# A change to a kernel

A Trainium2 kernel in Tile. Each change is traced through the code before it is run; then its result is given, and at the end why.

## The inputs

From the reference program:

~~~python
D_MODEL = 1024
BATCH = 1
SEQ = 512
DEPTH = 2
GRID_W = 64
CTX_LEN = 256
CHUNK = 128
A_GROUPS = 4
A_W = D_MODEL // 2
A_GROUP_DIM = A_W // A_GROUPS
B_HEAD_DIM = 64
B_W = D_MODEL // 2
B_HEADS = B_W // B_HEAD_DIM
WIN_H = 8
WIN_W = 16
MIX_IN = 2 * A_W + 3 * B_W
MIX_OUT = A_W + B_W
CONV_K = 31
CONV_W = D_MODEL
FFN = 4 * D_MODEL
N_EVEN = (DEPTH + 1) // 2
N_ODD = DEPTH // 2
EPS = 1e-6
NEG = -1e30
kernel_name = "hybrid_gmlp_natten_conformer_dit"
_drawn_inputs = setup_inputs
def setup_inputs(seed: int = 0) -> dict:
    key = jax.random.key(seed)
    ks = jax.random.split(key, 24)
    f32 = jnp.float32
    nrm = lambda k, shape, s: jax.random.normal(k, shape, f32) * s
    D = D_MODEL
    return {
        "x": nrm(ks[0], (BATCH, SEQ, D), 1.0),
        "c": nrm(ks[1], (BATCH, D), 1.0),
        "ctx": nrm(ks[2], (BATCH, CTX_LEN, D), 1.0),
        "c_ctx": nrm(ks[3], (D,), 1.0),
        "w_mod": nrm(ks[4], (DEPTH, D, 6 * D), 0.5 * D ** -0.5),
        "b_mod": nrm(ks[5], (DEPTH, 6 * D), 0.02),
        "norm_g": 1.0 + nrm(ks[6], (DEPTH, 2, D), 0.05),
        "w_in": nrm(ks[7], (N_EVEN, D, MIX_IN), D ** -0.5),
        "w_out": nrm(ks[8], (N_EVEN, MIX_OUT, D), MIX_OUT ** -0.5),
        "ln_v_g": 1.0 + nrm(ks[9], (N_EVEN, A_W), 0.05),
        "w_sp": nrm(ks[10], (N_EVEN, A_GROUPS, CHUNK, CHUNK), CHUNK ** -0.5),
        "b_sp": 1.0 + nrm(ks[11], (N_EVEN, A_GROUPS, CHUNK), 0.1),
        "rpb": nrm(ks[12], (N_EVEN, B_HEADS, 2 * WIN_H - 1, 2 * WIN_W - 1), 0.1),
        "w_pw1": nrm(ks[13], (N_ODD, D, 2 * CONV_W), D ** -0.5),
        "b_pw1": nrm(ks[14], (N_ODD, 2 * CONV_W), 0.02),
        "w_dw": nrm(ks[15], (N_ODD, CONV_K, CONV_W), CONV_K ** -0.5),
        "b_dw": nrm(ks[16], (N_ODD, CONV_W), 0.02),
        "ln_c_g": 1.0 + nrm(ks[17], (N_ODD, CONV_W), 0.05),
        "ln_c_b": nrm(ks[18], (N_ODD, CONV_W), 0.02),
        "w_pw2": nrm(ks[19], (N_ODD, CONV_W, D), CONV_W ** -0.5),
        "b_pw2": nrm(ks[20], (N_ODD, D), 0.02),
        "w_ff1": nrm(ks[21], (DEPTH, D, FFN), D ** -0.5),
        "w_ff2": nrm(ks[22], (DEPTH, FFN, D), FFN ** -0.5),
        "final_g": 1.0 + nrm(ks[23], (D,), 0.05),
    }
def setup_inputs(seed=0):
    import zlib
    import numpy as np
    out = dict(_drawn_inputs(seed))
    spreads = {}
    factors = {'ctx': 129.424,
     'ln_v_g': 7.194,
     'b_sp': 3.472,
     'rpb': 52.464,
     'b_pw1': 8.0,
     'b_dw': 8.0,
     'ln_c_g': 6.062,
     'ln_c_b': 28.23,
     'b_pw2': 8.0,
     'c_ctx': 8.0}
    for name, (base, spread) in spreads.items():
        noise = np.random.default_rng([zlib.crc32(name.encode()), seed]).standard_normal(out[name].shape)
        drawn = base * np.exp(spread * noise) if base else spread * noise
        out[name] = __import__('jax').numpy.asarray(drawn.astype(out[name].dtype))
    for name, factor in factors.items():
        out[name] = (out[name] * factor).astype(out[name].dtype)
    return out
~~~

## The kernel

This version passes the check below. Parts that the changes do not touch are left out, as marked.

~~~python
import math
from collections import deque
from contextlib import ExitStack
import numpy as np
import concourse.bass as bass
import concourse.tile as tile
from concourse import mybir
from concourse._compat import with_exitstack
F32 = mybir.dt.float32
F32R = mybir.dt.float32r
AF = mybir.ActivationFunctionType
ALU = mybir.AluOpType
AX = mybir.AxisListType
P = 128
D = 1024
KC = D // P
T = 512
TC = 256
H = T // 2
EPS = 1e-6
NEG = -1e30
CONV_K = 31
PAD = CONV_K // 2
VECTOR_CONV = (1, 2, 3)
V_BMOD = 0
V_NG = V_BMOD + 96
V_FG = V_NG + 32
V_LNV = V_FG + 8
V_BPW1 = V_LNV + 4
V_WDW = V_BPW1 + 16
V_BDW = V_WDW + 8 * CONV_K
V_LCG = V_BDW + 8
V_LCB = V_LCG + 8
V_BPW2 = V_LCB + 8
NV = V_BPW2 + 8
C_ID = 0
C_ANTI = C_ID + P
C_HEAD = C_ANTI + P
C_TAP = C_HEAD + 2
C_MASK = C_TAP + 32
NC_ = C_MASK + 3 * 256
KSTART = [0, 8, 24, 32]
KKIND = [0, 1, 1, 2]
SHIFT = [0, -8, -8, -16]
@with_exitstack
def body(ctx: ExitStack, tc: tile.TileContext, I: dict, out: bass.AP):
    nc = tc.nc
    act, dve, pool, pe, sync = nc.scalar, nc.vector, nc.gpsimd, nc.tensor, nc.sync
    ctx.enter_context(tc.manual_schedule())
    cp = ctx.enter_context(tc.tile_pool(name="consts", bufs=1))
    wp = ctx.enter_context(tc.tile_pool(name="weights", bufs=1))
    bp = ctx.enter_context(tc.tile_pool(name="blocks", bufs=1))
    pp = ctx.enter_context(tc.tile_pool(name="psum", bufs=8, space=bass.MemoryType.PSUM))
    uid = [0]
    def nm(s):
        uid[0] += 1
        return f"{s}_{uid[0]}"
    def bank():
        return pp.tile([P, 512], F32, tag="ps", name=nm("ps"))
    def blk(dt=F32, s="b"):
        return bp.tile([P, 512], dt, tag="blk", name=nm(s), bufs=18)
    def slot(dt=F32, cols=512, s="t"):
        return bp.tile([P, cols], dt, tag="tmp", name=nm(s), bufs=6)
    def small(cols=8, s="sm"):
        return bp.tile([P, cols], F32, tag="small", name=nm(s), bufs=24)
    FULL = [(0, T)]
    HALVES = [(0, H), (H, T)]
    def mm3(ps, w, a, first, last):
        pe.matmul(ps, w[0], a[0], start=first, stop=False)
        pe.matmul(ps, w[1], a[0], start=False, stop=False)
        pe.matmul(ps, w[0], a[1], start=False, stop=last)
    def split(hi, lo, src, e=None, el=None):
        (e or act.copy)(hi, src)
        (el or dve).tensor_tensor(lo, src, hi.bitcast(F32), op=ALU.subtract)
    class Pieces:
        def __init__(self, parts):
            self.parts = parts
        def __getitem__(self, at):
            _, k, c = at
            return self.parts[k // 2][:, k % 2, c]
    class Weights:
        def __init__(self, srcs):
            self.srcs = srcs
            self.raws, self.his, self.extra = {}, {}, {}
            self.loaded = self.cut = self.used = self.freed = 0
        def load(self):
            n = self.loaded
            if n >= len(self.srcs):
                return
            self.loaded += 1
            t = wp.tile([P, KC, 256], F32, tag="raw", name=nm("raw"), bufs=2)
            sync.dma_start(t, self.srcs[n].rearrange("p (k c) -> p k c", c=256))
            self.raws[n] = t
        def pieces(self, n=1, el=None):
            for _ in range(n):
                i, q = divmod(self.cut, 4)
                held = sum(t not in self.extra for t in range(self.freed, i))
                if i >= self.loaded or (held > 1 and i not in self.extra):
                    return
                if q == 0:
                    if i in self.extra:
                        parts = self.extra[i]()
                    else:
                        hl = [wp.tile([P, KC, 256], F32R, tag=t, name=nm(t), bufs=2) for t in ("whi", "wlo")]
                        parts = [[t[:, 2 * j : 2 * j + 2, :] for j in range(4)] for t in hl]
                    self.his[i] = tuple(Pieces(t) for t in parts)
                hi, lo = self.his[i]
                e = (dve, pool)[q % 2] if el == "both" else el
                split(hi.parts[q], lo.parts[q], self.raws[i][:, 2 * q : 2 * q + 2, :], el=e)
                self.cut += 1
                if q == 3:
                    del self.raws[i]
                    self.load()
        def use(self):
            i = self.used
            self.used += 1
            while self.cut < 4 * (i + 1):
                before = self.cut
                self.pieces()
                assert self.cut > before
            return self.his.pop(i)
        def free(self):
            self.freed += 1
    ff_srcs = []
    for l in range(2):
        s = [I["w_ff1"][l, i] for i in range(4)]
        for g in range(1, 4):
            f1 = [I["w_ff1"][l, 4 * g + i] for i in range(4)]
            f2 = [I["w_ff2"][l, g - 1, i] for i in range(4)]
            s += [f1[0]] + (f2 + f1[1:] if g < 3 else f2[:3] + f1[1:] + f2[3:])
        ff_srcs.append(s + [I["w_ff2"][l, 3, i] for i in range(4)])
    w_in = I["w_in"]
    W = Weights([w_in[i] for i in (4, 5, 8, 9, 6, 7, 2, 3, 0, 1)] + [I["w_out"][i] for i in range(4)]
                + ff_srcs[0] + [I["w_pw1"][i] for i in range(8)] + [I["w_pw2"][i] for i in range(4)]
                + ff_srcs[1])
    aux = deque()
    def work(us):
        while aux and us > 0:
            queue = aux[0]
            cost, go = queue.popleft()
            go()
            us -= cost
            if not queue:
                aux.popleft()
            elif len(aux) > 1:
                aux[0], aux[1] = aux[1], aux[0]
    def steps(m, w, c, acts, evac, t0=0, t1=T, ks=range(KC), every=2):
        ks = list(ks)
        ps = bank()[:, : t1 - t0]
        for n, k in enumerate(ks):
            mm3(ps, (w[0][:, k, c : c + P], w[1][:, k, c : c + P]),
                (acts[k][0][:, t0:t1], acts[k][1][:, t0:t1]), n == 0, n == len(ks) - 1)
            if n % every == every - 1 and n < len(ks) - 1:
                yield
        evac(m, ps, t0, t1)
        yield
    def run(gen):
        for _ in gen:
            pass
    def together(ms, acts, evac, t0=0, t1=T, ks=range(KC), hook=None):
        ks = list(ks)
        pss = [bank()[:, : t1 - t0] for _ in ms]
        for n, k in enumerate(ks):
            a = acts[k][0][:, t0:t1], acts[k][1][:, t0:t1]
            for (m, w, c), ps in zip(ms, pss):
                pe.matmul(ps, w[0][:, k, c : c + P], a[0], start=n == 0, stop=False)
                pe.matmul(ps, w[1][:, k, c : c + P], a[0], start=False, stop=False)
            for (m, w, c), ps in zip(ms, pss):
                pe.matmul(ps, w[0][:, k, c : c + P], a[1], start=False, stop=n == len(ks) - 1)
            if hook:
                hook(n)
        return [lambda m=m, ps=ps: evac(m, ps, t0, t1) for (m, w, c), ps in zip(ms, pss)]
    def chunk(m, w, c, acts, evac, us, ks=range(KC), t0=0, t1=T, np_=2, el=None):
        ks = list(ks)
        ps = bank()[:, : t1 - t0]
        for n, k in enumerate(ks):
            mm3(ps, (w[0][:, k, c : c + P], w[1][:, k, c : c + P]),
                (acts[k][0][:, t0:t1], acts[k][1][:, t0:t1]), n == 0, n == len(ks) - 1)
        W.pieces(np_, el)
        work(us)
        evac(m, ps, t0, t1)
    ma = ExitStack()
    mpa = ma.enter_context(tc.tile_pool(name="mixer_a", bufs=1))
    def aslot(dt=F32, s="a"):
        return mpa.tile([P, 512], dt, tag="ablk", name=nm(s), bufs=12)
    cc = slot(cols=KC * 32, s="cc").rearrange("p (k m) -> p k m", m=32)
    sync.dma_start(cc, I["cc"])
    x0 = []
    for k in range(KC):
        t = aslot(s="x0")
        x0.append(t)
        sync.dma_start(t, I["xT"][:, k, :])
    st = ExitStack()
    sp = st.enter_context(tc.tile_pool(name="start", bufs=1))
    wmA = []
    def graw():
        return wp.tile([P, 2048], F32, tag="graw", name=nm("graw"), bufs=1)
    def load_wmA(i):
        w = graw() if i == 0 else sp.tile([P, 2048], F32, name=f"wmA{i}")
        sync.dma_start(w, I["wmA"][i])
        wmA.append(w.rearrange("p (k n) -> p k n", k=2))
    vec = cp.tile([P, NV], F32, name="vec")
    sync.dma_start(vec, I["vec"])
    kon = cp.tile([P, NC_], F32, name="kon")
    sync.dma_start(kon[:, :C_MASK], I["kon"][:, :C_MASK])
    for i in range(4):
        load_wmA(i)
    W.load()
    W.load()
    for i in range(4, 8):
        load_wmA(i)
    sync.dma_start(kon[:, C_MASK:], I["kon"][:, C_MASK:])
    ctile = []
    for k in range(0, KC, 2):
        t = aslot(s="ctx")
        sync.dma_start(t.rearrange("p (a b) -> p a b", b=TC), I["ctxT"][:, k : k + 2, :])
        ctile += [t[:, :TC], t[:, TC:]]
    ident = kon[:, C_ID : C_ID + P]
    anti = kon[:, C_ANTI : C_ANTI + P]
    ones = cp.tile([P, P], F32, name="ones")
    pool.memset(ones, 1.0)
    epsc = cp.tile([P, 1], F32, name="epsc")
    pool.memset(epsc, EPS)
    expo = cp.tile([P, 2], F32, name="expo")
    pool.memset(expo, -0.5)
    eps4 = cp.tile([P, 1], F32, name="eps4")
    pool.memset(eps4, 4 * EPS)
    def vcol(base, i, n=1):
        return vec[:, base + i : base + i + n]
    def preload(func):
        act.activation(small(1, "pre"), epsc, func)
    mods = {}
    class SumSq:
        def __init__(self, e=None):
            self.acc = self.late = None
            self.e = e or dve
        def add(self, src, t0, t1):
            if self.acc is None:
                self.acc = blk(s="acc")
                self.done = 0
            if self.done < t1:
                assert self.done == t0
                self.done = t1
                act.activation(self.acc[:, t0:t1], src, AF.Square)
                return
            sq = slot(cols=t1 - t0, s="sq")
            act.activation(sq, src, AF.Square)
            self.flush()
            self.late = sq, t0, t1
        def flush(self):
            if self.late:
                sq, t0, t1 = self.late
                self.e.tensor_tensor(self.acc[:, t0:t1], self.acc[:, t0:t1], sq, op=ALU.add)
                self.late = None
        def total(self, t0, t1):
            self.flush()
            self.ps = bank()[:, : t1 - t0]
            pe.matmul(self.ps, ones, self.acc[:, t0:t1], start=True, stop=True)
        def rstd(self, t0, t1):
            r = slot(cols=t1 - t0, s="rstd")
            act.activation(r, self.ps, AF.Sqrt, bias=epsc, scale=1.0 / D)
            dve.reciprocal(r, r)
            return r
    def gain(norm, s):
        t = small(8, "gs")
        dve.scalar_tensor_tensor(t, s, 1.0, vcol(V_NG, norm * 8, 8), op0=ALU.add, op1=ALU.mult)
        return t
    def modulate(items, r, alt):
        low = None
        for k, (src, gs, sh, hi, lo) in enumerate(items):
            t = slot(cols=src.shape[-1], s="t")
            dve.scalar_tensor_tensor(t, src, gs, r, op0=ALU.mult, op1=ALU.mult)
            if alt(k):
                act.activation(t, t, AF.Identity, bias=sh)
                act.copy(hi, t)
            else:
                act.activation(hi, t, AF.Identity, bias=sh)
            if low:
                low()
            def low(t=t, sh=sh, hi=hi, lo=lo, k=k):
                if alt(k):
                    pool.tensor_tensor(lo, t, hi.bitcast(F32), op=ALU.subtract)
                else:
                    dve.scalar_tensor_tensor(lo, t, sh, hi.bitcast(F32), op0=ALU.add, op1=ALU.subtract)
            yield
        low()
        yield
    def pair(s="h"):
        return blk(F32R, s + "hi"), blk(F32R, s + "lo")
    sc = blk(s="sc")[:, : KC * 32].rearrange("p (k m) -> p k m", m=32)
    act.activation(sc, cc, AF.Silu)
    ss = SumSq()
    for k in range(KC):
        ss.add(x0[k], 0, T)
    ss.total(0, T)
    r0 = ss.rstd(0, T)
    modA, gsA = [], []
    pmod = {}
    def mod_products(f, k0, k1):
        if k0 == 0:
            pmod[f] = bank()[:, :256]
        for k in range(k0, k1):
            for g in range(4):
                pe.matmul(pmod[f][32 * g : 32 * g + 32, :], sc[:, k, :],
                          wmA[4 * f + k // 2][:, k % 2, g * 256 : (g + 1) * 256],
                          start=k == 0, stop=k == KC - 1)
    def mod_columns(f):
        pm = pmod[f]
        ms = slot(cols=256, s="ms")
        act.copy(ms, pm)
        pmt = bank()[:, :256]
        for j in range(2):
            pe.transpose(pmt[:, j * P : (j + 1) * P], ms[:, j * P : (j + 1) * P], ident)
        m = cp.tile([P, 2, 2, 4], F32, name=f"modA{f}")
        gs = cp.tile([P, 2, 4], F32, name=f"gsA{f}")
        bm = vcol(V_BMOD, 0, 16).rearrange("p (s f g j) -> p f s g j", s=2, f=2, g=2)[:, f]
        for v in range(2):
            dve.tensor_tensor(
                m[:, v].rearrange("p s (g j) -> p s g j", g=2),
                pmt.rearrange("p (j s g m) -> p m s g j", j=2, s=2, g=2)[:, v], bm, op=ALU.add)
            dve.scalar_tensor_tensor(gs[:, v, :], m[:, v, 1, :], 1.0, vcol(V_NG, 4 * f, 4),
                                     op0=ALU.add, op1=ALU.mult)
        modA.append(m)
        gsA.append(gs)
    def colA(v, k):
        f, j = divmod(k, 4)
        return gsA[f][:, v, j : j + 1], modA[f][:, v, 0, j : j + 1]
    h = [pair() for _ in range(KC)]
    q0 = [bank() for _ in range(4)]
    def first_products(k0, k1):
        for k in range(k0, k1):
            for n in range(4):
                w, c = wqk[n // 2], (n % 2) * P
                mm3(q0[n], (w[0][:, k, c : c + P], w[1][:, k, c : c + P]), h[k], k == 0, k == KC - 1)
    def first_operand(f):
        return modulate([(x0[k], *colA(0, k), h[k][0], h[k][1]) for k in range(4 * f, 4 * f + 4)], r0,
                        lambda k: False)
    mod_products(0, 0, 8)
    mod_columns(0)
    mod = first_operand(0)
    next(mod)
    W.pieces(1)
    next(mod)
    W.pieces(4)
    run(mod)
    W.pieces(3)
    wqk = {0: W.use(), 1: W.use()}
    first_products(0, 3)
    mod_products(1, 0, 6)
    first_products(3, 4)
    mod_products(1, 6, 8)
    cs = SumSq(pool)
    for k in range(KC):
        cs.add(ctile[k], 0, TC)
    mod_columns(1)
    mod = first_operand(1)
    next(mod)
    cB = cp.tile([P, D], F32, name="cB")
    for i in range(2):
        pb = bank()
        for k in range(4):
            dgc = slot(cols=P, s="dgc")
            pool.tensor_scalar(dgc, ident, sc[:, 4 * i + k, 0:1], None, op0=ALU.mult)
            pe.matmul(pb[:, k * P : (k + 1) * P], ones, dgc, start=True, stop=True)
        act.copy(cB[:, i * 512 : (i + 1) * 512], pb)
    run(mod)
    st.close()
    first_products(4, 5)
    cs.total(0, TC)
    rc = cs.rstd(0, TC)
    first_products(5, 8)
    gemv_srcs = [(0, 2), (0, 3), (0, 4), (0, 5)] + [(1, q) for q in range(6)]
    for l, q in gemv_srcs:
        mods[(l, q)] = cp.tile([P, 8], F32, name=f"mod{l}{q}")
    gemv_tile = {}
    gpool = [None, 1]
    gs_ = ExitStack()
    def gemv_load(i):
        if i < 40:
            if gpool[0] and i % 2:
                t = gpool[0].tile([P, 2048], F32, tag="graw2", name=nm("graw2"), bufs=1)
            else:
                t = graw()
            sync.dma_start(t, I["wmB"][i])
            gemv_tile[i] = t
    def gemv(j):
        i, e = divmod(j, 2)
        l, q = gemv_srcs[j // 8]
        wv = gemv_tile[i][:, e * D : (e + 1) * D]
        dve.tensor_tensor_reduce(
            out=wv, in0=wv, in1=cB, scale=1.0, scalar=vcol(V_BMOD, l * 48 + q * 8 + j % 8),
            op0=ALU.mult, op1=ALU.add, accum_out=mods[(l, q)][:, j % 8 : j % 8 + 1])
        if e:
            del gemv_tile[i]
            while gpool[1] < (i + 3 if gpool[0] else i + 2):
                gemv_load(gpool[1])
                gpool[1] += 1
    def queue_gemv(j0, j1):
        jobs = [(1.2, lambda j=j: gemv(j)) for j in range(j0, j1)]
        if aux:
            aux[0].extend(jobs)
        else:
            aux.append(deque(jobs))
    mix = ExitStack()
    mp = mix.enter_context(tc.tile_pool(name="mixer", bufs=1))
    def mslot(dt=F32, s="m"):
        return mp.tile([P, 512], dt, tag="mblk", name=nm(s), bufs=14)
    def perm(t):
        return t.rearrange("p (b r c) -> p r b c", b=8, r=8)
    def tok(t):
        return t.rearrange("p (r b c) -> p r b c", b=8, r=8)
    q_s, k_s, kc_s, v_s = {}, {}, {}, {}
    def evac_qk(m, ps, t0, t1):
        kind, p_ = m
        if kind == "q":
            for e in range(2):
                t = slot(s="qt")
                act.activation(perm(t), tok(ps), AF.Copy, scale=kon[:, C_HEAD + e : C_HEAD + e + 1])
                pr = (aslot(F32R, "qh"), aslot(F32R, "ql"))
                split(pr[0], pr[1], t, dve.tensor_copy)
                q_s[2 * p_ + e] = pr
        else:
            t = slot(s="kt")
            act.copy(perm(t), tok(ps))
            pr = (mslot(F32R, "kh"), mslot(F32R, "kl"))
            split(pr[0], pr[1], t, dve.tensor_copy)
            k_s[p_] = pr
    hc = []
    for k in range(KC):
        t = mslot(F32R, "hc")
        hc.append((t[:, :TC], t[:, TC:]))
    run(modulate([(ctile[k], *colA(1, k), hc[k][0], hc[k][1]) for k in range(KC)], rc, lambda k: k % 2 == 1))
    preload(AF.Exp)
    for n in range(4):
        evac_qk(("qk"[n % 2], n // 2), q0[n], 0, T)
    def ctx_k(p_, w, c):
        ps = bank()[:, :TC]
        for k in range(KC):
            mm3(ps, (w[0][:, k, c : c + P], w[1][:, k, c : c + P]), hc[k], k == 0, k == KC - 1)
            if k == 3:
                yield
        t = mslot(F32R, "kc")
        act.copy(t[:, :TC], ps)
        dve.tensor_tensor(t[:, TC:], ps, t[:, :TC].bitcast(F32), op=ALU.subtract)
        kc_s[p_] = (t[:, :TC], t[:, TC:])
        yield
    def turn_v(m, t):
        v = mp.tile([P, 7, P], F32, tag="vtok", name=nm("vtok"), bufs=2)
        pa, pb = bank(), bank()
        for i in range(4):
            pe.transpose(pa[:, i * P : (i + 1) * P], t[:, i * P : (i + 1) * P], ident)
        for i in range(3):
            pe.transpose(pb[:, i * P : (i + 1) * P], t[:, i * P + 64 : (i + 1) * P + 64], ident)
        act.copy(v[:, 0:4, :].rearrange("p a b -> p (a b)"), pa)
        act.copy(v[:, 4:7, :].rearrange("p a b -> p (a b)"), pb[:, : 3 * P])
        v_s[m] = v
    later = deque()
    def evac_v(m, ps, t0, t1):
        t = aslot(s="vt")
        act.copy(perm(t), tok(ps))
        later.append(lambda: turn_v(m, t))
    def do_later():
        while later:
            later.popleft()()
    vc = [mp.tile([P, 512], F32, tag="vc", name=f"vc{i}", bufs=2) for i in range(2)]
    def ctx_v(i, w, n):
        ps = bank()[:, :256]
        for k in range(KC):
            hh, hl = hc[k][0][:, n * P : (n + 1) * P], hc[k][1][:, n * P : (n + 1) * P]
            pe.matmul(ps, hh, w[0][:, k, :], start=k == 0, stop=False)
            pe.matmul(ps, hl, w[0][:, k, :], start=False, stop=False)
            pe.matmul(ps, hh, w[1][:, k, :], start=False, stop=k == KC - 1)
            if k == 3:
                yield
        act.copy(vc[n][:, i * 256 : (i + 1) * 256], ps)
        yield
    def values(i):
        w = W.use()
        for e in range(2):
            yield from steps(2 * i + e, w, e * P, h, evac_v)
        yield from ctx_v(i, w, 0)
        if i == 0:
            do_later()
        yield from ctx_v(i, w, 1)
        W.free()
    def project(p_):
        w = W.use()
        yield from steps(("q", p_), w, 0, h, evac_qk)
        yield from steps(("k", p_), w, P, h, evac_qk)
        yield from ctx_k(p_, w, P)
        W.free()
    biases = mp.tile([P, 13, 256], F32, name="biases")
    pool.memset(biases[:, 12, :], 0.0)
    def load_bias(hd):
        rev = mp.tile([P, 272], F32, tag="rev", name=nm("rev"), bufs=2)
        src = I["rpb"]
        for b in range(2):
            sync.dma_start(
                rev[64 * b : 64 * b + 64, :265],
                bass.AP(src.tensor, src.offset + hd * 465 + 8 * b, [[31, 8], [1, 8], [1, 265]]))
        return rev
    def head_bias(hd, rev):
        ps = bank()
        pe.matmul(ps[:, :265], anti, rev[:, :265], start=True, stop=True)
        bt = biases[:, 3 * (hd % 4) : 3 * (hd % 4) + 3, :]
        for kind, sh in enumerate((0, -8, -16)):
            for b in range(2):
                o = 16 + sh + 16 * b
                dve.tensor_tensor(
                    bt[:, kind, 128 * b : 128 * b + 128].rearrange("p (b r c) -> p b r c", r=8, c=8),
                    ps[:, o : o + 248].rearrange("p (r w) -> p r w", w=31)[:, :, :16].rearrange(
                        "p r (b c) -> p b r c", c=8),
                    kon[:, C_MASK + kind * 256 + 128 * b : C_MASK + kind * 256 + 128 * b + 128].rearrange(
                        "p (b r c) -> p b r c", r=8, c=8),
                    op=ALU.add)
    gmv = mp.tile([P, 4, 4, 2], F32, name="gmv")
    gn, u_s = {}, {}
    def gelu2(dst, ps, n):
        t = slot(cols=n, s="gelu")
        act.activation(t, ps, AF.Square, scale=math.sqrt(0.044715))
        dve.scalar_tensor_tensor(t, t, 1.0, ps, op0=ALU.add, op1=ALU.mult)
        act.activation(t, t, AF.Tanh, scale=math.sqrt(2.0 / math.pi))
        dve.scalar_tensor_tensor(dst, t, 1.0, ps, op0=ALU.add, op1=ALU.mult)
    def gate(i):
        w = W.use()
        for n in range(4):
            ps = bank()[:, :256]
            for k in range(KC):
                hh, hl = h[k][0][:, n * P : (n + 1) * P], h[k][1][:, n * P : (n + 1) * P]
                pe.matmul(ps, hh, w[0][:, k, :], start=k == 0, stop=False)
                pe.matmul(ps, hl, w[0][:, k, :], start=False, stop=False)
                pe.matmul(ps, hh, w[1][:, k, :], start=False, stop=k == KC - 1)
                if k == 3:
                    yield
            if i == 0:
                gn[n] = mslot(s="gn")
            gt = gn[n][:, i * 256 : (i + 1) * 256]
            gelu2(gt, ps, 256)
            for e in range(2):
                bs = small(6, "bs")
                dve.bn_stats(bs, gt[:, e * P : (e + 1) * P])
                dve.bn_aggr(gmv[:, n, 2 * i + e, :], bs)
            yield
        W.free()
    def gate_norm():
        sd = mp.tile([P, 16], F32, name="gsd")
        act.activation(sd, gmv[:, :, :, 1].rearrange("p a b -> p (a b)"), AF.Sqrt, bias=eps4)
        dve.reciprocal(sd, sd)
        for n in range(4):
            for g in range(4):
                dve.tensor_scalar(gn[n][:, g * P : (g + 1) * P], gn[n][:, g * P : (g + 1) * P],
                                  gmv[:, n, g, 0:1], sd[:, 4 * n + g : 4 * n + g + 1],
                                  op0=ALU.subtract, op1=ALU.mult)
    def evac_u(m, ps, t0, t1):
        u_s[m] = mslot(s="u")
        gelu2(u_s[m], ps, T)
    def content(i):
        w = W.use()
        for e in range(2):
            yield from steps(2 * i + e, w, e * P, h, evac_u)
        W.free()
    units = [(p_, j) for p_ in range(4) for j in range(4)]
    sm, pts, po, yb, tot = {}, {}, {}, {}, {}
    def scores(u):
        p_, j = units[u]
        b0 = KSTART[j] // 8
        if j == 0:
            tot[p_] = mp.tile([P, 8], F32, tag="tot", name=nm("tot"), bufs=2)
        kk = tuple(k_s[p_][i][:, b0 * 64 : b0 * 64 + 256] for i in range(2))
        pss = []
        for e in range(2):
            hd = 2 * p_ + e
            ps = bank()
            qh = tuple(q_s[hd][i][:, j * P : (j + 1) * P] for i in range(2))
            mm3(ps[:, :256], qh, kk, True, True)
            mm3(ps[:, 256:], qh, kc_s[p_], True, True)
            pss.append(ps)
        res = []
        for e in range(2):
            hd = 2 * p_ + e
            s = mp.tile([P, 512], F32, tag="s", name=nm("s"), bufs=4)
            t = small(4, "st")
            kind = 3 * (hd % 4) + KKIND[j]
            dve.tensor_tensor_reduce(
                out=s.rearrange("p (a b) -> p a b", b=256), in0=pss[e].rearrange("p (a b) -> p a b", b=256),
                in1=biases[:, kind : 13 : 12 - kind, :], scale=-1.0, scalar=3e38,
                op0=ALU.add, op1=ALU.min, accum_out=t[:, 0:1])
            act.activation(s, s, AF.Exp, bias=t[:, 0:1], scale=-1.0, accum_out=tot[p_][:, 4 * e + j : 4 * e + j + 1])
            res.append(s)
        sm[u] = res
    def turn(u):
        pts[u] = []
# ... lines 593 to 595 left out
        for e in range(2):
# ... lines 597 to 600 left out
            t = mp.tile([P, 512], F32, tag="pt", name=nm("pt"), bufs=2)
            (dve.tensor_copy if e else act.copy)(t, pt)
            pts[u].append(t)
        del sm[u]
    def weigh(u):
        p_, j = units[u]
        if j == 0:
            po[p_] = bank()
        b0 = KSTART[j] // 8
        i0 = b0 // 2 if b0 % 2 == 0 else 4 + b0 // 2
        for i in range(4):
            for e in range(2):
                hd = 2 * p_ + e
                lv = v_s[p_][:, i0 + i, e * 64 : e * 64 + 64] if i < 2 else vc[i - 2][:, hd * 64 : hd * 64 + 64]
                pe.matmul(po[p_][e * 64 : e * 64 + 64, j * P : (j + 1) * P], lv,
                          pts[u][e][:, i * P : (i + 1) * P], start=i == 0, stop=i == 3)
        del pts[u]
        if j == 3:
            pr = bank()
            for i in range(4):
                for e in range(2):
                    pe.matmul(pr[64 * e : 64 * e + 64, i * P : (i + 1) * P],
                              tot[p_][:, 4 * e + i : 4 * e + i + 1].to_broadcast([P, 64]), ident,
                              start=True, stop=True)
            rs = slot(s="rs")
            act.copy(rs, pr)
            b = aslot(s="yb")
            dve.tensor_tensor(tok(b), perm(po[p_]), perm(rs), op=ALU.mult)
            yb[p_] = b
    revs = {hd: load_bias(hd) for hd in range(2)}
    gemv_load(0)
    queue_gemv(0, 24)
    run(ctx_k(0, wqk[0], P))
    W.free()
    W.pieces(4)
    run(ctx_k(1, wqk[1], P))
    W.free()
    for n, _ in enumerate(values(0)):
        if n in (2, 4):
            head_bias(n // 2 - 1, revs.pop(n // 2 - 1))
        W.pieces(1)
        if n % 3 == 2:
            work(1)
    gate_in = {}
    def filling():
        yield from values(1)
        yield from project(2)
        yield from project(3)
        for name, s in (("bsp", I["b_sp"].partition_broadcast(P)), ("wsp", I["w_spT"])):
            gate_in[name] = mslot(s=name).rearrange("p (g q) -> p g q", q=P)
            sync.dma_start(gate_in[name], s)
        yield from gate(0)
        yield from gate(1)
        yield from content(0)
        yield from content(1)
    fill = filling()
    nfill = [0]
    def more(n):
        for _ in range(n):
            if next(fill, 1) is None:
                nfill[0] += 1
            W.pieces(1)
    NU = len(units)
    for u in range(NU):
        scores(u)
        more(1)
        if u >= 2:
            weigh(u - 2)
        more(1)
        p_, j = units[u]
        if u >= 1:
            turn(u - 1)
        if p_ < 3 and j in (0, 1):
            revs[2 * p_ + 2 + j] = load_bias(2 * p_ + 2 + j)
        if p_ < 3 and j in (1, 2):
            head_bias(2 * p_ + 1 + j, revs.pop(2 * p_ + 1 + j))
        more(1)
        work(1)
        if u in (7, 11):
            later.popleft()()
        if u >= 8:
            more(1)
    weigh(NU - 2)
    turn(NU - 1)
    more(2)
    weigh(NU - 1)
    gate_norm()
    more(100)
    y = {}
    for p_ in range(4):
        y[4 + p_] = pair(s="y")
        split(y[4 + p_][0], y[4 + p_][1], yb[p_])
    for g in range(4):
        ps = bank()
        for n in range(4):
            pe.matmul(ps[:, n * P : (n + 1) * P], gn[n][:, g * P : (g + 1) * P], gate_in["wsp"][:, g, :],
                      start=True, stop=True)
        s = slot(s="sg")
        dve.scalar_tensor_tensor(
            s.rearrange("p (n q) -> p n q", q=P), ps.rearrange("p (n q) -> p n q", q=P),
            vcol(V_LNV, g), gate_in["bsp"][:, g : g + 1, :].to_broadcast([P, 4, P]), op0=ALU.mult, op1=ALU.add)
        dve.scalar_tensor_tensor(s, s, 0.5, u_s[g], op0=ALU.mult, op1=ALU.mult)
        y[g] = pair(s="y")
        split(y[g][0], y[g][1], s)
    mix.close()
    ma.close()
    xp = ctx.enter_context(tc.tile_pool(name="stream", bufs=1))
    x = xp.tile([P, KC, T], F32, name="x")
    for i in range(2):
        sync.dma_start(x[:, 4 * i : 4 * i + 4, :], I["xT"][:, 4 * i : 4 * i + 4, :])
    def residual(gate, ss):
        def evac(m, ps, t0, t1):
            dve.scalar_tensor_tensor(x[:, m, t0:t1], ps, gate[:, m : m + 1], x[:, m, t0:t1],
                                     op0=ALU.mult, op1=ALU.add)
            if ss is not None:
                ss.add(x[:, m, t0:t1], t0, t1)
        return evac
    def norm_between(acts, evac, ss, norm, l, qs, qc, evac_next, ids, third, ks=range(KC),
                     between=lambda: None):
        (a0, a1), (b0, b1) = HALVES
        hs = [pair() for _ in range(KC)]
        W.extra[W.used + 2] = third
        w = W.use()
        for i in range(2):
            chunk(4 + i, w, i * P, acts, evac, 2, ks, np_=4, el="both")
        W.free()
        gs = gain(norm, mods[(l, qc)])
        sh = mods[(l, qs)]
        w = W.use()
        def halves(t0, t1, r):
            return modulate([(x[:, k, t0:t1], gs[:, k : k + 1], sh[:, k : k + 1],
                              hs[k][0][:, t0:t1], hs[k][1][:, t0:t1]) for k in range(KC)], r,
                            lambda k: k % 2 == 1)
        def go(gen, n=1):
            for _ in range(n):
                next(gen, None)
        chunk(6, w, 0, acts, evac, 0, ks, a0, a1, 3, "both")
        seven = together([(7, w, P)], acts, evac, a0, a1, ks)[0]
        seven()
        W.pieces(1, pool)
        box = {}
        def hook(n):
            if n == 4:
                ss.total(a0, a1)
                box["a"] = halves(a0, a1, ss.rstd(a0, a1))
        six = together([(6, w, 0)], acts, evac, b0, b1, ks, hook)[0]
        ma_ = box["a"]
        six()
        go(ma_, 2)
        seven = together([(7, w, P)], acts, evac, b0, b1, ks)[0]
        W.free()
        go(ma_, 2)
        seven()
        between()
        go(ma_)
        v0 = W.use()
        v1 = W.use()
        four = [(m, v, c) for m, v, c in zip(ids, (v0, v0, v1, v1), (0, P, 0, P))]
        def hook(n):
            if n == 2:
                ss.total(b0, b1)
                box["b"] = halves(b0, b1, ss.rstd(b0, b1))
            go(ma_)
            if n > 3:
                go(box["b"])
        ea = together(four, hs, evac_next, a0, a1, hook=hook)
        def hook(n):
            if n < 4:
                ea[n]()
            go(box["b"])
            if n > 3:
                W.pieces(1, "both")
        eb = together(four, hs, evac_next, b0, b1, hook=hook)
        W.free()
        W.free()
        for e in eb:
            e()
            W.pieces(1)
        return hs
    preload(AF.Sqrt)
    ss = SumSq()
    order = [4, 5, 6, 7, 0, 1, 2, 3]
    res = residual(mods[(0, 2)], ss)
    w0, w1 = W.use(), W.use()
    evs = together([(0, w0, 0), (1, w0, P), (2, w1, 0), (3, w1, P)], y, res, ks=order)
    W.free()
    W.free()
    for e in evs:
        e()
    def mlp(l, lead, us, tail):
        ff = ExitStack()
        if not l:
            gpool[0] = gs_.enter_context(tc.tile_pool(name="graw2", bufs=1))
        fp = ff.enter_context(tc.tile_pool(name=f"hidden{l}", bufs=1))
        ss = SumSq()
        hid = {}
        def evac1(m, ps, t0, t1):
            if m not in hid:
                hid[m] = tuple(fp.tile([P, T], F32R, tag="hid", name=nm("hid"), bufs=32) for _ in range(2))
            hi, lo = hid[m][0][:, t0:t1], hid[m][1][:, t0:t1]
            z = slot(cols=t1 - t0, s="z")
            act.activation(z, ps, AF.Relu)
            dve.tensor_tensor(z, z, z, op=ALU.mult)
            split(hi, lo, z)
        def third():
            ts = [[fp.tile([P, T], F32R, tag="hid", name=nm("w3"), bufs=32) for _ in range(2)] for _ in range(4)]
            return [[t[e].rearrange("p (k c) -> p k c", c=256) for t in ts] for e in range(2)]
        h = lead(evac1, [(0, i) for i in range(4)], third)
        def ff1(g, i):
            w = W.use()
            for e in range(2):
                chunk((g, 2 * i + e), w, e * P, h, evac1, us)
            W.free()
        def ff2(g, i):
            acts = [hid[(g, k)] for k in range(KC)]
            w = W.use()
            ev = residual(mods[(l, 5)], ss if g == 3 else None)
            for e in range(2):
                chunk(2 * i + e, w, e * P, acts, ev, us)
            W.free()
        ff1(0, 2)
        ff1(0, 3)
        for g in range(1, 4):
            ff1(g, 0)
            n2 = 4 if g < 3 else 3
            for i in range(n2):
                ff2(g - 1, i)
            for i in range(1, 4):
                ff1(g, i)
            for i in range(n2, 4):
                ff2(g - 1, i)
        for i in range(2):
            ff2(3, i)
        r = tail([hid[(3, k)] for k in range(KC)], residual(mods[(l, 5)], ss), ss, ff, third)
        return r
    queue_gemv(24, 80)
    TP = T + 2 * PAD + 1
    cv = {}
    def conv_begin():
        conv = ExitStack()
        vp = conv.enter_context(tc.tile_pool(name="conv", bufs=1))
        cv["stack"], cv["vp"] = conv, vp
        wq = vp.tile([P, KC, 32], F32, name="wq")
        sync.dma_start(wq, I["w_taps"])
        cv["wq"] = wq
        cv["matrices"] = {}
        cv["y"], cv["g"], cv["y4"] = {}, {}, {}
        preload(AF.Sigmoid)
    def evac_glu(m, ps, t0, t1):
# ... lines 850 to 856 left out
        if c not in cv["y"]:
            yt = vp.tile([P, TP], F32, tag="ypad", name=nm("ypad"), bufs=6)
            pool.memset(yt[:, :PAD], 0.0)
            pool.memset(yt[:, PAD + T :], 0.0)
            cv["y"][c] = yt
        yt = cv["y"][c]
        dve.scalar_tensor_tensor(yt[:, PAD + t0 : PAD + t1], ps, vcol(V_BPW1, c), cv["g"].pop((c, t0)),
                                 op0=ALU.add, op1=ALU.mult)
        if t1 < T:
            return
        z = vp.tile([P, T], F32, name=nm("zc"), tag="zc", bufs=8)
        zs[c] = z
        if c in VECTOR_CONV:
            def tap(k):
                if k == 0:
                    dve.tensor_scalar(z, yt[:, 0:T], vcol(V_WDW, c * CONV_K), vcol(V_BDW, c),
                                      op0=ALU.mult, op1=ALU.add)
                else:
                    dve.scalar_tensor_tensor(z, yt[:, k : k + T], vcol(V_WDW, c * CONV_K + k), z,
                                             op0=ALU.mult, op1=ALU.add)
            jobs = [(0.7, lambda k=k: tap(k)) for k in range(CONV_K)]
            aux.append(deque(jobs + [(1.8, lambda: take(c, dve))]))
        else:
            for g in range(4):
                y4 = vp.tile([P, T + 28], F32, tag="y4", name=nm("y4"), bufs=12)
                for u in range(4):
                    to, of = y4[32 * u : 32 * u + 32], yt[32 * g : 32 * g + 32, u : u + T + 28]
                    if c == 7 and g == 3:
                        act.copy(to, of)
                    else:
                        sync.dma_start(to, of)
                cv["y4"][c, g] = y4
    zs = {}
    def conv_weights(c):
        n = len(cv["matrices"]) % 2
        wd = cv["matrices"][c] = cv["wd"][:, n * 1024 : n * 1024 + 1024].rearrange("p (a b) -> p a b", b=32)
        pool.tensor_tensor(
            wd, kon[:, C_TAP : C_TAP + 32].unsqueeze(1).to_broadcast([P, 32, 32]),
            cv["wq"][:, c].unsqueeze(2).to_broadcast([P, 32, 32]), op=ALU.mult)
    def conv_steps(c, t0, t1):
        wd = cv["matrices"][c]
        ps = bank()[:, : t1 - t0]
        for k in range(8):
            if k == 3:
                yield
            for g in range(4):
                pe.matmul(ps[32 * g : 32 * g + 32, :], wd[:, g * 8 + k, :],
                          cv["y4"][c, g][:, 4 * k + t0 : 4 * k + t1], start=k == 0, stop=k == 7)
        act.activation(zs[c][:, t0:t1], ps, AF.Identity, bias=vcol(V_BDW, c))
        yield
    def conv_pe(c, t0=0, t1=T):
        run(conv_steps(c, t0, t1))
    def colsum(ps, t):
        pe.matmul(ps, ones, t, start=True, stop=True)
# ... lines 911 to 924 left out
    def conv_module(h):
        vp = cv["vp"]
        cv["sums", False] = tuple(vp.tile([P, T], F32, name=nm("lsum")) for _ in range(2))
# ... lines 928 to 930 left out
        def glu(c):
            w = W.use()
            chunk(("g", c), w, 0, h, evac_glu, 4.0, el=pool)
            chunk(("a", c), w, P, h, evac_glu, 4.0, el=pool)
            W.free()
# ... lines 936 to 940 left out
        def biased(ms):
            for m in ms:
                act.activation(x[:, m, :], x[:, m, :], AF.Identity, bias=bg[:, m : m + 1])
# ... lines 944 to 950 left out
        cv["m0"] = vp.tile([P, T], F32, name="m0")
# ... lines 952 to 977 left out
        def sums(t0, t1):
            ps = bank()[:, :4]
            for i in range(4):
                b = t0 + i % 2 * P
                pe.matmul(ps[:, i : i + 1], (lsum, lsq)[i // 2][:, b : b + P], ones[:, :1], start=True, stop=True)
            q = small(8, "q")
            dve.tensor_scalar(q[:, 0:4], ps, 1.0 / D, None, op0=ALU.mult)
            dve.tensor_tensor(q[:, 4:6], q[:, 0:2], q[:, 0:2], op=ALU.mult)
            dve.scalar_tensor_tensor(q[:, 4:6], q[:, 2:4], EPS, q[:, 4:6], op0=ALU.add, op1=ALU.subtract)
            pool.tensor_tensor(q[:, 2:4], q[:, 4:6], expo, op=ALU.pow)
            stat[t0] = q
        def stats(t0, t1):
            q = stat[t0]
            ps = bank()
            for i in range(4):
                pe.matmul(ps[:, i * P : (i + 1) * P], q[:, i : i + 1].to_broadcast([P, P]), ident,
                          start=True, stop=True)
            r = vp.tile([P, T], F32, tag="mur", name=nm("mur"), bufs=2)
            act.copy(r[:, :H], ps[:, :H])
            act.copy(r[:, H:], ps[:, H:])
            stat[t0] = r
# ... lines 999 to 1013 left out
        def go(gen, n=1):
            for _ in range(n):
                next(gen, None)
# ... lines 1017 to 1034 left out
        w0, w1 = W.use(), W.use()
        def hook(n):
            go(na)
            if n == 2:
                sums(b0, b1)
            if n == 4:
                stats(b0, b1)
                cv["nb"] = normed(b0, b1)
            if n > 4:
                go(cv["nb"])
# ... lines 1045 to 1061 left out
    def lead0(evac, ids, third):
        return norm_between(y, res, ss, 1, 0, 3, 4, evac, ids, third, order)
    def tail0(acts, ev, ss, ff, third):
        while aux:
            work(1)
        def free_gemv():
            ts = [wp.tile([P, 2048], F32R, tag="graw", name=nm("w3"), bufs=1),
                  gpool[0].tile([P, 2048], F32R, tag="graw2", name=nm("w3"), bufs=1)]
            return [[t[:, 512 * q : 512 * q + 512].rearrange("p (k c) -> p k c", c=256) for q in range(4)]
                    for t in ts]
        def between():
            ff.close()
            conv_begin()
# ... lines 1075 to 1078 left out
    def lead1(evac, ids, third):
        return norm_between(ch, ev, ssc, 3, 1, 3, 4, evac, ids, third)
    def tail1(acts, ev, ss, ff, third):
# ... lines 1082 to 1086 left out
        for t0, t1 in HALVES:
# ... lines 1088 to 1092 left out
            o = wp.tile([P, KC, H], F32, tag="raw", name=nm("o"), bufs=2)
# ... lines 1094 to 1099 left out
def _layout(inp):
    g = {k: np.asarray(v) for k, v in inp.items()}
    f = np.float32
    def cols(v):
        return v.reshape(-1, P).T
    def wt(w):
        k, n = w.shape
        return w.reshape(k // P, P, n // 256, 256).transpose(2, 1, 0, 3).reshape(n // 256, P, (k // P) * 256)
# ... lines 1108 to 1122 left out
    kon = np.zeros((P, NC_), f)
# ... lines 1124 to 1129 left out
        lo = c - 8
# ... lines 1131 to 1138 left out
    kon[:, C_TAP : C_TAP + 32] = np.tile(np.eye(32), (4, 1))
# ... lines 1140 to 1156 left out
def kernel(**inputs):
# ... lines 1158 to 1161 left out
    for name, a in _layout(inputs).items():
        arrays[f"in_{name}_dram"] = a
        args[name] = nc.dram_tensor(f"in_{name}_dram", a.shape, mybir.dt.from_np(a.dtype), kind="ExternalInput").ap()
    out = nc.dram_tensor("out_0_dram", (P, KC, T), F32, kind="ExternalOutput").ap()
# ... lines 1166 to 1171 left out
~~~

## The check

Each version is built for the chip and then run in the instruction-level simulator with its race detector on. The run must end, and the outputs must be finite and agree with the reference within bounds. A version can fail by a data race, a semaphore race, a deadlock, NaN or inf, wrong values, a read of memory that it has not written, or a refusal by the build. The simulator fills memory that was never written with NaN and refuses most reads of bytes that still belong to an earlier tile. Tile gives a tile its slot at its first write; tiles of one tag take their slots in the order in which the code first writes them, while other ready work may be reordered; a deadlock over slots is found when the kernel is built.

## Change 1, to the kernel above

~~~diff
--- before.py
+++ after.py
@@ -91,26 +91,28 @@
             t = wp.tile([P, KC, 256], F32, tag="raw", name=nm("raw"), bufs=2)
             sync.dma_start(t, self.srcs[n].rearrange("p (k c) -> p k c", c=256))
             self.raws[n] = t
+        def piece(self, i, q, el=None):
+            if q == 0:
+                if i in self.extra:
+                    parts = self.extra[i]()
+                else:
+                    hl = [wp.tile([P, KC, 256], F32R, tag=t, name=nm(t), bufs=2) for t in ("whi", "wlo")]
+                    parts = [[t[:, 2 * j : 2 * j + 2, :] for j in range(4)] for t in hl]
+                self.his[i] = tuple(Pieces(t) for t in parts)
+            hi, lo = self.his[i]
+            e = (dve, pool)[q % 2] if el == "both" else el
+            split(hi.parts[q], lo.parts[q], self.raws[i][:, 2 * q : 2 * q + 2, :], el=e)
+            self.cut += 1
+            if q == 3:
+                del self.raws[i]
+                self.load()
         def pieces(self, n=1, el=None):
             for _ in range(n):
                 i, q = divmod(self.cut, 4)
                 held = sum(t not in self.extra for t in range(self.freed, i))
                 if i >= self.loaded or (held > 1 and i not in self.extra):
                     return
-                if q == 0:
-                    if i in self.extra:
-                        parts = self.extra[i]()
-                    else:
-                        hl = [wp.tile([P, KC, 256], F32R, tag=t, name=nm(t), bufs=2) for t in ("whi", "wlo")]
-                        parts = [[t[:, 2 * j : 2 * j + 2, :] for j in range(4)] for t in hl]
-                    self.his[i] = tuple(Pieces(t) for t in parts)
-                hi, lo = self.his[i]
-                e = (dve, pool)[q % 2] if el == "both" else el
-                split(hi.parts[q], lo.parts[q], self.raws[i][:, 2 * q : 2 * q + 2, :], el=e)
-                self.cut += 1
-                if q == 3:
-                    del self.raws[i]
-                    self.load()
+                self.piece(i, q, el)
         def use(self):
             i = self.used
             self.used += 1
@@ -209,12 +211,12 @@
     W.load()
     for i in range(4, 8):
         load_wmA(i)
-    sync.dma_start(kon[:, C_MASK:], I["kon"][:, C_MASK:])
     ctile = []
     for k in range(0, KC, 2):
         t = aslot(s="ctx")
         sync.dma_start(t.rearrange("p (a b) -> p a b", b=TC), I["ctxT"][:, k : k + 2, :])
         ctile += [t[:, :TC], t[:, TC:]]
+    sync.dma_start(kon[:, C_MASK:], I["kon"][:, C_MASK:])
     ident = kon[:, C_ID : C_ID + P]
     anti = kon[:, C_ANTI : C_ANTI + P]
     ones = cp.tile([P, P], F32, name="ones")
@@ -335,26 +337,6 @@
     def first_operand(f):
         return modulate([(x0[k], *colA(0, k), h[k][0], h[k][1]) for k in range(4 * f, 4 * f + 4)], r0,
                         lambda k: False)
-    mod_products(0, 0, 8)
-    mod_columns(0)
-    mod = first_operand(0)
-    next(mod)
-    W.pieces(1)
-    next(mod)
-    W.pieces(4)
-    run(mod)
-    W.pieces(3)
-    wqk = {0: W.use(), 1: W.use()}
-    first_products(0, 3)
-    mod_products(1, 0, 6)
-    first_products(3, 4)
-    mod_products(1, 6, 8)
-    cs = SumSq(pool)
-    for k in range(KC):
-        cs.add(ctile[k], 0, TC)
-    mod_columns(1)
-    mod = first_operand(1)
-    next(mod)
     cB = cp.tile([P, D], F32, name="cB")
     for i in range(2):
         pb = bank()
@@ -363,7 +345,33 @@
             pool.tensor_scalar(dgc, ident, sc[:, 4 * i + k, 0:1], None, op0=ALU.mult)
             pe.matmul(pb[:, k * P : (k + 1) * P], ones, dgc, start=True, stop=True)
         act.copy(cB[:, i * 512 : (i + 1) * 512], pb)
+    mod_products(0, 0, 8)
+    mod_columns(0)
+    W.piece(0, 0, pool)
+    mod = first_operand(0)
+    next(mod)
+    W.piece(0, 1, pool)
+    W.piece(1, 0)
+    next(mod)
+    W.piece(1, 1)
+    next(mod)
+    W.piece(0, 2, pool)
+    W.piece(1, 2)
     run(mod)
+    W.piece(0, 3, pool)
+    W.piece(1, 3)
+    wqk = {0: W.use(), 1: W.use()}
+    first_products(0, 2)
+    mod_products(1, 0, 2)
+    first_products(2, 3)
+    mod_products(1, 2, 4)
+    first_products(3, 4)
+    mod_products(1, 4, 8)
+    mod_columns(1)
+    cs = SumSq(pool)
+    for k in range(KC):
+        cs.add(ctile[k], 0, TC)
+    run(first_operand(1))
     st.close()
     first_products(4, 5)
     cs.total(0, TC)
@@ -425,6 +433,13 @@
             pr = (mslot(F32R, "kh"), mslot(F32R, "kl"))
             split(pr[0], pr[1], t, dve.tensor_copy)
             k_s[p_] = pr
+    def first_v():
+        ts = [mp.tile([P, 512], F32R, tag="s", name=nm("w3"), bufs=4) for _ in range(4)]
+        lo = wp.tile([P, 2048], F32R, tag="graw", name=nm("w3"), bufs=1)
+        return [[t.rearrange("p (k c) -> p k c", c=256) for t in
+                 (ts if e == 0 else [lo[:, 512 * q : 512 * q + 512] for q in range(4)])] for e in range(2)]
+    W.extra[2] = first_v
+    W.pieces(4, pool)
     hc = []
     for k in range(KC):
         t = mslot(F32R, "hc")
@@ -479,10 +494,10 @@
         for e in range(2):
             yield from steps(2 * i + e, w, e * P, h, evac_v)
         yield from ctx_v(i, w, 0)
+        yield from ctx_v(i, w, 1)
+        W.free()
         if i == 0:
             do_later()
-        yield from ctx_v(i, w, 1)
-        W.free()
     def project(p_):
         w = W.use()
         yield from steps(("q", p_), w, 0, h, evac_qk)
@@ -628,19 +643,16 @@
             dve.tensor_tensor(tok(b), perm(po[p_]), perm(rs), op=ALU.mult)
             yb[p_] = b
     revs = {hd: load_bias(hd) for hd in range(2)}
-    gemv_load(0)
-    queue_gemv(0, 24)
     run(ctx_k(0, wqk[0], P))
     W.free()
-    W.pieces(4)
     run(ctx_k(1, wqk[1], P))
     W.free()
     for n, _ in enumerate(values(0)):
         if n in (2, 4):
             head_bias(n // 2 - 1, revs.pop(n // 2 - 1))
         W.pieces(1)
-        if n % 3 == 2:
-            work(1)
+    gemv_load(0)
+    queue_gemv(0, 24)
     gate_in = {}
     def filling():
         yield from values(1)
@@ -675,7 +687,7 @@
         if p_ < 3 and j in (1, 2):
             head_bias(2 * p_ + 1 + j, revs.pop(2 * p_ + 1 + j))
         more(1)
-        work(1)
+        work(2 if u % 2 else 1)
         if u in (7, 11):
             later.popleft()()
         if u >= 8:
@@ -781,12 +793,15 @@
     ss = SumSq()
     order = [4, 5, 6, 7, 0, 1, 2, 3]
     res = residual(mods[(0, 2)], ss)
-    w0, w1 = W.use(), W.use()
-    evs = together([(0, w0, 0), (1, w0, P), (2, w1, 0), (3, w1, P)], y, res, ks=order)
-    W.free()
+    w = W.use()
+    evs = together([(0, w, 0), (1, w, P)], y, res, ks=order)
     W.free()
     for e in evs:
         e()
+    w = W.use()
+    for i in range(2):
+        chunk(2 + i, w, i * P, y, res, 2, order, el="both")
+    W.free()
     def mlp(l, lead, us, tail):
         ff = ExitStack()
         if not l:
~~~

### Trace

1. The hunks in order:
   - `Weights.piece(i, q, el)` is split out of `pieces`. It touches tags `whi`, `wlo`, `raw` and the counter `cut`.
   - The DMA of `kon[:, C_MASK:]` moves behind the four `ctx` DMAs.
   - The start section is reordered. The `cB` loop comes first (`dgc` in tag `tmp`, banks `pb`), explicit `piece` calls alternate weights 0 and 1, `mod_products(1, ...)` is cut at 2 and 4, and `cs` moves behind `mod_columns(1)`.
   - `first_v` and `W.extra[2]` are new: four tiles of tag `s` (mixer pool) and one of tag `graw`. `W.pieces(4, pool)` follows.
   - In `values`, `do_later()` moves behind the second `ctx_v` and `W.free()`.
   - `W.pieces(4)` between the two `ctx_k` calls goes, `work(1)` in the values loop goes, and `gemv_load(0)`/`queue_gemv(0, 24)` move behind that loop.
   - The unit loop uses `work(2 if u % 2 else 1)`.
   - The first `w_out` stage becomes one `together` of two columns and two `chunk` calls.

2. Does `piece` skip a guard that mattered? The calls are (0,0), (0,1), (1,0), (1,1), (0,2), (1,2), (0,3), (1,3). Each weight has its q run 0 to 3, so `self.his[i]` exists before parts 1 to 3. Two weights need two `whi` and two `wlo` tiles, and both tags have `bufs=2`. `raws[0]` and `raws[1]` come from the two `W.load()` calls. Piece (0,3) deletes `raws[0]` and loads source 2 into its slot; `raws[1]` still holds the other slot for (1,3), which then loads source 3. After this `cut` = 8 and `loaded` = 4. No `pieces` call sits inside the sequence to read a half-way `cut`. `use()` twice finds 8 >= 4 and 8 >= 8.

3. Are the inputs of the moved `cB` loop written? `ident` is in `kon[:, :C_MASK]`, loaded before; `sc` is written by `act.activation(sc, cc, AF.Silu)` above. `dgc` is SBUF on Pool, and `pb` is written by PE and read by ScalarE, so no engine touches a memory it lacks. Each of the four matmuls into `pb` is `start=True, stop=True` on disjoint columns. The flag clears bits of the whole bank but not data, as the Trainium skill's PSUM page says, and nothing accumulates there. The mask columns are first read in `head_bias`, which is later code than the moved DMA, and Tile orders that read behind it.

4. Do the `modulate` steps still cover every operand? Four items give five yields. Three `next` calls and a `run` finish them, including the last `low()`, before `first_products(0, 2)`. The products then run 0-2, 2-3, 3-4, 4-5, 5-8, so `start` falls at k=0 and `stop` at k=7 once each. `mod_products(1, ...)` runs 0-2, 2-4, 4-8: the bank is made at k0=0 and all eight k are summed before `mod_columns(1)`. Its accumulation is interleaved with `q0`; do they share a bank? `pmod[1]` and each `q0[n]` are separate `bank()` tiles, so one `start` cannot clear the other's bits.

5. Can slots run out in the start section?
   - PSUM: four `q0`, `pmod[1]`, `pmt` and the `cs` bank are seven of eight even if all are live.
   - Tag `blk`: `sc`, the `cs` accumulator and 16 tiles of `h` are 18 of 18. The accumulator of `ss` was last read by `ss.total(0, T)` and its slot is free by then. `sc` has its last reader in `mod_products(1, 4, 8)`.
   - Tag `tmp` (6): `r0` stays live and `sq` or `t` come two at a time; `ms` ends with its transposes. `rc` is made after `run(first_operand(1))`, when `r0` is done.

   Every tile written here is released by earlier code, so no in-order engine waits on its own later work.

6. `first_v`: with `cut` = 8, i = 2 and `held` = 2, is the piece refused? `held > 1 and i not in self.extra` is false because 2 is in `extra`, and 2 < `loaded` = 4. Four pieces bring `cut` to 12, and the last loads source 4. The shapes: `ts[q]` is [128, 512] viewed as [128, 2, 256], and `lo[:, 512q : 512q+512]` is viewed the same way, equal to `raws[2][:, 2q : 2q+2, :]`. `Pieces` returns `parts[k // 2][:, k % 2, c]`, so k=0 reads part 0 row 0, k=5 part 2 row 1, k=7 part 3 row 1. `steps` and `ctx_v` index with three items, as the class needs. All 16 half-rows are written before `values(0)` reads them.

7. Who else owns those slots? `graw` (one slot) held `wmA[0]`, last read in `mod_products(0, 0, 8)`. `lo` follows, with readers in `values(0)`. `gemv_load(0)` now comes after the whole loop over `values(0)`, so its DMA waits on PE work that depends on nothing later in the sync queue. Had it stayed above, the order would be different, but the line was moved. Tag `s` has four slots, all taken by `ts`; `scores(0)` first writes `s` after `values(0)`. Sizes agree: [P, 512] and [P, 2048] with 4-byte types, so neither pool grows.

8. The later weight count: in the values loop `freed` = 2. For i = 3 `held` counts only 2, which is in `extra`, giving 0; for i = 4 it is 1; for i = 5 it is 2 and refused. `values(0)` has 4 + 4 + 2 + 2 = 12 yields, so pieces 12 to 19 are cut by n = 7 and the rest return. The two `whi` slots hold 3 and 4, whose former owners 0 and 1 had last readers in `ctx_k` before. When `values(0)` frees, `freed` = 3 and i = 5 is still refused; at `freed` = 4 it may take the slot of 3. `use` of 5 comes with `freed` = 5, so its assertion on progress holds.

9. `do_later()` runs when the generator resumes after its last yield, inside the loop's final step. `v_s[0]` and `v_s[1]` are therefore written before `weigh(0)` at u = 2. `vt` tiles live longer: eight `q_s` tiles plus two are 10 of 12 `ablk`. The queue `later` is empty again before `values(1)` adds its two entries, popped at u = 7 and 11.

10. Are the modulation vectors complete? One job costs 1.2, so `work(1)` runs one and `work(2)` runs two. Sixteen units give 8 + 16 = 24 jobs, exactly j = 0 to 23, which fill `mods` (0,2), (0,3), (0,4). For j = 1, i = 0, tile 1 is loaded; for j = 23, i = 11, tile 12 is loaded. Later j = 24 finds tile 12, and after j = 25 the rule `i + 3` loads 13 in `graw2` and 14 in `graw`. `residual(mods[(0, 2)], ss)` reads finished columns. At the new `chunk` calls `aux` is empty, so `work(2)` does nothing.

11. The `w_out` stage: `more(100)` leaves `freed` = 10 and `cut` = 48. `use()` gives 10, then `free` makes 11, and `use()` gives 11. The two chunks cut weight 12 (`held` = 1) to `cut` = 52, with lows on VectorE and Pool over SBUF. `W.extra[W.used + 2]` is still index 14. In `norm_between` weight 12 is ready, the first chunk cuts 13, the second cuts 14 through `third`. Columns 0 to 3 are evacuated once each in order; the sum of squares starts at m = 0, and `chunk(2 + i, w, i * P, ...)` matches weight 11.

12. Weighing: no count, slot or shape disagrees. The riskiest new access is the low half of weight 2 in the single `graw` slot, shared with the gemv stream; it is closed by `gemv_load(0)` standing after the loop over `values(0)`. The second is the out-of-order cut, closed by eight `piece` calls that fill both weights before `use()`. Left-out lines in `turn` do not involve the new tiles as far as the printed parts show. The forecast is that the version will pass.

Verdict before the run: it passes the check (chance of passing: 88 in 100).

### Result

The version passed the check.

## Why change 1 passed

A near version read memory that it had not written, or went out of bounds:

~~~text
RuntimeError: Attempt to read data for sbuf tensor mod04_484 (id: 101) accessed memory that's partially uninitialized
~~~

From that version to this one:

~~~diff
--- before.py
+++ after.py
@@ -688,5 +688,5 @@
             head_bias(2 * p_ + 1 + j, revs.pop(2 * p_ + 1 + j))
         more(1)
-        work(1)
+        work(2 if u % 2 else 1)
         if u in (7, 11):
             later.popleft()()
@@ -794,10 +794,13 @@
     order = [4, 5, 6, 7, 0, 1, 2, 3]
     res = residual(mods[(0, 2)], ss)
-    w0, w1 = W.use(), W.use()
-    evs = together([(0, w0, 0), (1, w0, P), (2, w1, 0), (3, w1, P)], y, res, ks=order)
-    W.free()
+    w = W.use()
+    evs = together([(0, w, 0), (1, w, P)], y, res, ks=order)
     W.free()
     for e in evs:
         e()
+    w = W.use()
+    for i in range(2):
+        chunk(2 + i, w, i * P, y, res, 2, order, el="both")
+    W.free()
     def mlp(l, lead, us, tail):
         ff = ExitStack()
~~~

The place that could most easily break is the supply of `gemv` jobs. Each costs 1.2, so `work(1)` runs one and `work(2)` runs two. `queue_gemv(0, 24)` queues 24 jobs, eight per vector; jobs 16 to 23 write `mods[(0, 4)]`, which `gain(norm, mods[(l, qc)])` reads whole.

The earlier kernel ran 4 jobs in the `values(0)` loop, 16 in the unit loop and 4 in the two `chunk` calls of `norm_between` that stand before `gain`: 24. The change removes the first four. `work(2 if u % 2 else 1)` more than makes up for them: 8 + 16 = 24 by the end of the unit loop. The other hunk also adds calls that drain the queue: the two new `chunk` calls pass `us` = 2, and would run 4 jobs if any were left.

The near version kept `work(1)`: 16 jobs in the unit loop and 4 in those `chunk` calls, 20 in all. Jobs 20 to 23, columns 4 to 7 of `mods[(0, 4)]`, were still unrun at `gain`. The message names `mod04` and says "partially uninitialized", which fits columns 0 to 3 written. It names no reading instruction; `gain` is the likely one.

The rule comes from the code and the message: Tile orders a read behind writes already issued and cannot supply one that the program issues later.

On a chip. No chip run of this version is shown, and a pass in the simulator leaves that open.

The trace in hindsight. Step 10 decided it: 8 + 16 = 24 jobs, "exactly j = 0 to 23", with `mods` (0,2), (0,3) and (0,4) complete. It did not name `gain` as the reader of (0,4), nor count the 20 jobs that come before it when both `work(1)` and the old `w_out` stage are kept (with the two new `chunk` calls even `work(1)` gives 16 + 4 + 4 = 24), and step 12 ranked the `graw` slot as riskier. The pass settles, for the simulator, the `graw` and `s` slot sharing of step 7 and the slot counts of steps 5 and 8. Step 12 leaned in part on `turn`, whose lines are partly left out, and said so.

To carry over. When a change removes or moves calls that drain a queue of deferred jobs, recount the jobs run before the first reader of each result, including those run by later stages that stand before that reader.
